# A change to a kernel

A Trainium2 kernel in raw Bass. Each change is traced through the code before it is run; then its result is given, and at the end why.

## The inputs

From the reference program:

~~~python
D_MODEL = 1024
BATCH = 1
SEQ = 512
DEPTH = 2
N_MIXERS = 2
N_RWKV = (DEPTH + N_MIXERS - 1) // N_MIXERS
N_MLA = DEPTH // N_MIXERS
NORM_EPS = 1e-6
RWKV_HEAD = 64
RWKV_HEADS = D_MODEL // RWKV_HEAD
DECAY_LORA = 64
ICLR_LORA = 64
VRES_LORA = 32
GATE_LORA = 160
GN_EPS = 64e-5
MLA_HEADS = 16
QK_NOPE = 64
QK_ROPE = 32
V_HEAD = 64
Q_LORA = 384
KV_LORA = 256
ROPE_THETA = 10000.0
Q_BLOCK = 128
N_EXPERTS = 16
EXPERT_FF = 1024
EC_CAPACITY = 2
kernel_name = 'hybrid_rwkv7_mla_ecmoe_encoder'
~~~

The reference program's inputs, by name, type and shape:

~~~text
x: float32 [1, 512, 1024]
positions: int32 [1, 512]
norm_mix_g: float32 [2, 1024]
norm_ffn_g: float32 [2, 1024]
rw_mu: float32 [1, 6, 1024]
rw_wr: float32 [1, 1024, 1024]
rw_wk: float32 [1, 1024, 1024]
rw_wv: float32 [1, 1024, 1024]
rw_wo: float32 [1, 1024, 1024]
rw_w0: float32 [1, 2, 1024]
rw_w1: float32 [1, 2, 1024, 64]
rw_w2: float32 [1, 2, 64, 1024]
rw_a0: float32 [1, 2, 1024]
rw_a1: float32 [1, 2, 1024, 64]
rw_a2: float32 [1, 2, 64, 1024]
rw_g1: float32 [1, 1024, 160]
rw_g2: float32 [1, 160, 1024]
rw_kk: float32 [1, 1024]
rw_ka: float32 [1, 1024]
rw_rk: float32 [1, 16, 64]
rw_gn_g: float32 [1, 1024]
rw_gn_b: float32 [1, 1024]
rw_v0: float32 [0, 1024]
rw_v1: float32 [0, 1024, 32]
rw_v2: float32 [0, 32, 1024]
mla_w_in: float32 [1, 1024, 672]
mla_q_norm_g: float32 [1, 384]
mla_kv_norm_g: float32 [1, 256]
mla_w_uq: float32 [1, 384, 1536]
mla_w_ukv: float32 [1, 256, 2048]
mla_q_head_g: float32 [1, 96]
mla_k_head_g: float32 [1, 96]
mla_w_o: float32 [1, 1024, 1024]
moe_router: float32 [2, 1024, 16]
moe_w_gate: float32 [2, 16, 1024, 1024]
moe_w_up: float32 [2, 16, 1024, 1024]
moe_w_down: float32 [2, 16, 1024, 1024]
~~~

## The kernel

This version passes the check below. Parts that the changes do not touch are left out, as marked.

~~~python
from contextlib import ExitStack
import numpy as np
import concourse.bass as bass
from concourse import mybir
F32 = mybir.dt.float32
I32 = mybir.dt.int32
ALU = mybir.AluOpType
ACT = mybir.ActivationFunctionType
AX = mybir.AxisListType.X
P = 128
D = 1024
S = 512
NT = S // P
ND = D // P
# ... lines 15 to 33 left out
NE = 16
FF = 1024
CAP = 2 * S // NE
# ... lines 37 to 41 left out
class Jobs:
    def __init__(self, order, count=(0,) * NB):
        self.at, self.count = {}, list(count)
        for name, bank in order:
            self.count[bank] += 1
            self.at[name] = (bank, self.count[bank])
    def __getitem__(self, name):
        return self.at[name]
def trunk(nc, a):
    with ExitStack() as ctx:
        sem = lambda name: ctx.enter_context(nc.semaphore(name))
# ... lines 53 to 63 left out
        def place(start):
            at = [start]
            def take(*shape):
                n = int(np.prod(shape))
                v = arena[:, at[0]:at[0] + n]
                at[0] += n
                assert at[0] <= ARENA, at[0]
# ... lines 71 to 75 left out
            take.at = at
# ... lines 77 to 88 left out
        AFTER_H = common.at[0]
# ... lines 90 to 101 left out
        assert pre.at[0] <= ARENA - (3 * ND * S + 4 * S)
# ... lines 103 to 122 left out
        blocks_at = body.at[0]
        blocks = [[body(2, NT, CH) for _ in range(2)] for _ in range(LEVELS)]
        Um = [body(2, NT, CH) for _ in range(2)]
        inverse_at = body.at[0]
# ... lines 127 to 130 left out
        assert over.at[0] <= body.at[0]
# ... lines 132 to 134 left out
        assert over.at[0] <= blocks_at + LEVELS * 2 * S
# ... lines 136 to 138 left out
        assert body.at[0] <= ARENA - (3 * ND * S + 4 * S), (body.at[0], ARENA - (3 * ND * S + 4 * S))
# ... lines 140 to 150 left out
        rstd4 = tiny(4)
        iota_s = tiny(CAP)
        proj = place(AFTER_H + D)
        wo_sb = proj(ND, D)
        assert proj.at[0] <= RING0
# ... lines 156 to 160 left out
        xeT = moe(ND, 2 * CAP)
        hidT = [moe(ND, CAP) for _ in range(2)]
# ... lines 163 to 167 left out
        pick = moe(NT, 2 * CAP)
        pick_gate = moe(NT, 2 * CAP)
        assert moe.at[0] <= RING0 - CHUNK
        aff = tiny(NT * (NE + 2)).rearrange("p (t e) -> p t e", t=NT)
        slot = tiny(NT * (NE + 2)).rearrange("p (t e) -> p t e", t=NT)
# ... lines 173 to 175 left out
        affT, workT, maskT, cumT = fin(S), fin(S), fin(S), fin(S)
        assert fin.at[0] >= proj.at[0]
        lgT, router_pad, sel, gcol = fin(S), fin(ND, 32), fin(NE), fin(ND)
        top8 = fin(8)
        logit = fin(NT, NE)
        iota_i = fin(CAP).bitcast(I32)
        token_i = fin(NT).bitcast(I32)
        assert fin.at[0] <= RING0 - ND * NE
        router_sb = arena[:, RING0 - ND * NE:RING0].rearrange("p (k n) -> p k n", k=ND)
# ... lines 185 to 190 left out
        assert inp.at[0] <= mla.at[0]
# ... lines 192 to 223 left out
        free = [sem(f"bank_free{b}") for b in range(NB)]
# ... lines 225 to 240 left out
        state_ready = [sem(f"state_ready{d}") for d in range(2)]
        keys_added, corrections_added, parts_added = sem("keys_added"), sem("corrections_added"), sem("parts_added")
        ycen_ready = sem("y_centred")
        ysq_ready = sem("y_squares")
        yvar_ready = sem("y_variance")
        yrstd_ready = sem("y_rstd")
        ynorm_ready = sem("y_normed")
        x_ready = sem("x_ready")
        router_ready = sem("router_ready")
        logit_ready = sem("logit_ready")
        exp_ready = sem("exp_ready")
        aff_ready = sem("aff_ready")
# ... lines 253 to 258 stand in the diff
        crstd_ready = sem("crstd_ready")
        cnorm_ready = sem("cnorm_ready")
        red_ready = sem("angles_reduced")
        trig_ready = sem("trig_ready")
        freq_ready = sem("freq_ready")
        krstd_ready = sem("krstd_ready")
        k_ready = sem("k_ready")
        qksq_ready = sem("qksq_ready")
        qkss_ready = sem("qkss_ready")
        qkrstd_ready = sem("qkrstd_ready")
        qk_ready = sem("qk_ready")
        max_ready = sem("max_ready")
        prob_ready = sem("prob_ready")
        banks = full + free
        norm_sems = banks + [sq_ready, rstd_ready, h_ready]
        inputs_sems = banks + [mix_ready, gate_ready]
        prep_sems = banks + [cols_ready, ksq_ready, knorm_clamped, knorm_root, cum_ready, exps_ready, operands_ready]
# ... lines 276 to 282 stand in the diff
        arrive = sem("arrive")
        arrive_sp = sem("arrive_sp")
        go = {e: sem(f"go_{e}") for e in ("pe", "act", "dve", "sp")}
        ld_x = sem("ld_x")
        ld_x2 = sem("ld_x2")
        ld_gain = [sem(f"ld_gain{n}") for n in range(4)]
        ld_vec = sem("ld_vec")
        ld_lora = sem("ld_lora")
        ld_pair = sem("ld_pair")
        ld_gate = sem("ld_gate")
        y_stored, ld_y = sem("y_stored"), sem("ld_y")
        ld_wo = [sem(f"ld_wo{n}") for n in range(2)]
# ... lines 295 to 307 left out
        ld_rows = [sem(f"ld_rows{n}") for n in range(2)]
        block = ctx.enter_context(nc.Block())
        def meet(eng, name):
            eng.drain().then_inc(arrive_sp if name == "sp" else arrive, 1)
            eng.wait_ge(go[name], 1)
            eng.sem_clear(go[name])
        def meet_pool(pool, used, names=("pe", "act", "dve")):
            pool.drain()
            pool.wait_ge(arrive, 3)
            pool.sem_clear(arrive)
            if "sp" in names:
                pool.wait_ge(arrive_sp, 1)
                pool.sem_clear(arrive_sp)
            numbers = sorted(s.num for s in used)
            while numbers:
                n = 1
                while n < len(numbers) and numbers[n] == numbers[0] + n:
                    n += 1
                pool.sem_clear(range(numbers[0], numbers[0] + n))
                numbers = numbers[n:]
            for n in names:
                pool.sem_inc(go[n], 1)
# ... lines 330 to 338 left out
        def job_read(eng, jobs, name):
            b, n = jobs[name]
            eng.wait_ge(free[b], n)
        norm_jobs = Jobs([(k, k) for k in range(ND)])
# ... lines 343 to 353 left out
        def norm_pool(pool):
# ... lines 355 to 357 left out
            nc.gpsimd.tensor_tensor(rstd4, ssum, mhalf[:, 0:4], ALU.pow).then_inc(rstd_ready, 1)
        def norm_dve(dve, n):
            dve.wait_ge(ld_gain[n], 16)
            dve.wait_ge(rstd_ready, 1)
            for t in range(NT):
                nc.vector.scalar_tensor_tensor(h_tok[:, t, :], x_sb[:, t, :], rstd4[:, t:t + 1], gain_row,
# ... lines 364 to 375 left out
        pre_jobs = Jobs([("cols", 0), ("w", 1), ("a", 2), ("ga", 3), ("gb", 4)])
# ... lines 377 to 430 left out
        half = [slice(n * CH, (n + 1) * CH) for n in range(2)]
# ... lines 432 to 470 left out
        order = []
        for u in range(NPAIR):
            order += [(("LR", 0, h, u), 2 + h) for h in range(2)] + [(("L", h, u), 6 + h) for h in range(2)]
            order += [(("LR", 1, h, u), 4 + h) for h in range(2)]
            order += [(("bonus", u), 6), (("vt", u), 7), (("at0", u), 0), (("bt0", u), 1)]
            order += [(("MR", 0, h, u), 2 + h) for h in range(2)]
            order += [(("kt0", u), 6), (("at1", u), 7), (("bt1", u), 0), (("kt1", u), 1)]
            order += [(("MR", 1, h, u), 4 + h) for h in range(2)]
            more = u < NPAIR - 1
            for piece in FILL[:4] if more else []:
                order += prep_jobs(piece, u)
            order += [(("yT", u), 7)] if u else []
            order += [(("x0", 0, u), 6), (("x0", 1, u), 7)]
            order += prep_jobs(FILL[4], u) if more else []
            for lv in range(LEVELS):
                order += [(("X", lv, d, u), 2 * d) for d in range(2)]
                if lv < LAST:
                    order += [(("T", lv, d, u), 2 * d) for d in range(2)]
                order += [(("U", lv, d, u), {0: (4, 0), LAST: (0, 4)}.get(lv, (4, 5))[d]) for d in range(2)]
            order += [(("PQ", d, h, u), 2 * d + h) for d in range(2) for h in range(2)]
            order += [(("N", d, u), 4 + d) for d in range(2)]
            order += [(("ZM", d, p, u), 2 * d + p) for d in range(2) for p in range(2)]
            order += [(("v", u), 7)] if more else []
            order += [(("g", u), 6), (("y", 0, u), 0), (("y", 1, u), 1)]
        rj = Jobs(order + [(("yT", NPAIR), 7)])
# ... lines 496 to 498 left out
        pj = Jobs(alone + [(("v", 0), 6)])
        def bc(v, *shape):
            return v.to_broadcast(list(shape))
# ... lines 502 to 504 left out
        token = lambda c: slice(c * CH, (c + 1) * CH)
# ... lines 506 to 553 left out
        def prep_cols(dve, pair):
            nc.vector.tensor_copy(pc.unsqueeze(2), cols.rearrange("p (g q) -> p g q", q=ND)[:, :, bass.ds(pair, 1)])
# ... lines 556 to 558 left out
        def prep_dve(dve, piece, jb, u, par):
# ... lines 560 to 599 left out
            if piece[0] == "ops" and 2 in piece[2]:
# ... lines 601 to 605 left out
                nc.vector.tensor_copy(end_dec[par][:, d, :].unsqueeze(2), end)
# ... lines 607 to 630 left out
        def across(pe, kind, st, d, u):
            bs = [open_job(pe, rj, (kind, d, h, u)) for h in range(2)]
            for m in range(NT):
                for p in range(2):
                    c = 2 * m + p
                    last = [nc.tensor.matmul(bs[h][half[p], m * P:(m + 1) * P], st[half[h], token(c)],
# ... lines 637 to 645 left out
        def inverse_step(pe, name, there, lands, st, mv):
            open_job(pe, rj, name)
            v = two_banks(name)
            for m in range(NT):
                for h in range(2):
                    for p in range(2):
                        q = swapped(p, h, there)
                        last = nc.tensor.matmul(v[swapped(p, h, lands), h, token(m)], st(q, h, m), mv(q, h, m), start=True, stop=True)
            last.then_inc(full[rj[name][0]], 1)
        def within(pe, name, w, st, mv):
            b = open_job(pe, rj, name)
            for h in range(2):
                for m in range(NT):
                    for p in range(2):
                        o = (h * NT + m) * w
                        last = nc.tensor.matmul(b[half[p], o:o + w], st(half[p], h, m), mv(half[p], h, m), start=True, stop=True)
            last.then_inc(full[rj[name][0]], 1)
        def pairs_pe(pe):
            for u in range(NPAIR):
# ... lines 665 to 763 left out
                for d in range(2):
                    job_read(pe, rj, ("U", LEVELS - 1, d, u))
                    job_read(pe, rj, ("x0", d, u))
                    job_read(pe, rj, (f"at{d}", u))
# ... lines 768 to 825 left out
                def out_part(mv, st, first):
                    for h in range(2):
                        for m in range(NT):
                            for q in half:
                                last = nc.tensor.matmul(ys[h][q, token(m)], st(q, h, m), mv(q, h, m), start=(first and m == 0),
# ... lines 831 to 955 left out
        def pairs_pool(pool):
            for u in range(NPAIR):
                def take_blocks(lv, d):
                    nc.gpsimd.tensor_tensor(blocks[lv][d].rearrange("p h m j -> p (h m) j"), LRB[d].rearrange("p h m a j -> p (h m) a j")[:, :, 0, :],
                                            bc(level_mask[:, lv, :].unsqueeze(1), P, 2 * NT, CH), ALU.mult).then_inc(blocks_ready, 1)
                for d in range(2):
# ... lines 962 to 965 left out
                    nc.gpsimd.tensor_tensor(Um[d].rearrange("p h m j -> p (h m) j"), blocks[0][d].rearrange("p h m j -> p (h m) j"),
                                            bc(eye.unsqueeze(1), P, 2 * NT, CH), ALU.add).then_inc(blocks_ready, 1)
# ... lines 968 to 973 left out
        def y_centre(dve):
# ... lines 975 to 978 left out
            nc.vector.tensor_tensor(y3, y3, bc(stat.unsqueeze(2), P, 8, HEAD), ALU.subtract).then_inc(ycen_ready, 1)
# ... lines 980 to 982 left out
        def y_scale(dve, n):
            dve.wait_ge(yrstd_ready, n)
            nc.vector.tensor_tensor(ysq.rearrange("p (g v) -> p g v", v=HEAD), y3, bc(rstd8.unsqueeze(2), P, 8, HEAD), ALU.mult).then_inc(ynorm_ready, 1)
# ... lines 986 to 997 left out
        def pairs_dve(dve):
            for u in range(NPAIR):
                more = u < NPAIR - 1
                def masked(kind, d, dst):
                    for h in range(2):
                        name = (kind, d, h, u)
                        b = job_full(dve, rj, name)
                        nc.vector.tensor_tensor(dst[:, h, :, 0:2, :].rearrange("p m a j -> p m (a j)"), b[:, :].rearrange("p (m x) -> p m x", m=NT),
                                                bc(strict_incl[d].rearrange("p a j -> p (a j)").unsqueeze(1), P, NT, P), ALU.mult).then_inc(free[rj[name][0]], 1)
# ... lines 1007 to 1009 left out
                for h in range(2):
                    name = ("L", h, u)
                    b = job_full(dve, rj, name)
                    nc.vector.tensor_tensor(Tm[:, h].rearrange("p d (m j) -> p d m j", j=CH), b[:, :].rearrange("p (d m j) -> p d m j", d=2, j=CH),
                                            bc(lower4.unsqueeze(2), P, 2, NT, CH), ALU.mult).then_inc(free[rj[name][0]], 1)
# ... lines 1015 to 1023 left out
                for lv in range(LEVELS):
                    for d in range(2):
                        name = ("X", lv, d, u)
                        job_full(dve, rj, name)
                        nc.vector.tensor_tensor(Xm[d].rearrange("p (h m) j -> p h m j", h=2), two_banks(name).rearrange("p h (m j) -> p h m j", j=CH),
                                                bc(eye.unsqueeze(1).unsqueeze(1), P, 2, NT, CH), ALU.add).then_inc(free[rj[name][0]], 1)
# ... lines 1030 to 1050 left out
                for d in range(2):
                    for p in range(2):
                        name = ("ZM", d, p, u)
                        b = job_full(dve, rj, name)[:, :].rearrange("p (m a j) -> p m a j", m=NT, a=2)
                        nc.vector.tensor_tensor(ZM[d][:, p, :, 1, :], b[:, :, 1, :], bc(eye.unsqueeze(1), P, NT, CH), ALU.add)
# ... lines 1056 to 1078 left out
        order = []
        for t in range(NT):
            order += [(("out", t, z), (2 * t + z) % 4) for z in range(2)]
            order += [(("tr", t, i), 4 + i) for i in range(2)] + [(("lg", t), 6 + t % 2)]
        order += [("sel", 0), ("at", 1), ("st", 2)]
        ojs = [Jobs(order, rj.count), Jobs(order)]
        tile = lambda t: slice(t * P, (t + 1) * P)
        def out_pe(pe, n):
            oj = ojs[n]
            pe.wait_ge(ld_wo[n], 16)
            def out(t, z, ks=range(ND)):
                b = open_job(pe, oj, ("out", t, z)) if 0 in ks else ps[oj[("out", t, z)][0]]
# ... lines 1091 to 1093 left out
                if ND - 1 in ks:
                    last.then_inc(full[oj[("out", t, z)][0]], 1)
            def turn_x(t):
                pe.wait_ge(x_ready, t + 1)
                for i in range(2):
                    b = open_job(pe, oj, ("tr", t, i))
# ... lines 1100 to 1102 left out
            def logits(t):
                for i in range(2):
                    job_read(pe, oj, ("tr", t, i))
                b = open_job(pe, oj, ("lg", t))
                for k in range(ND):
                    g = slice(k % 4 * 32, k % 4 * 32 + 32)
# ... lines 1109 to 1111 left out
            def select(t):
                job_read(pe, oj, ("lg", t))
                b = open_job(pe, oj, "sel")
                last = nc.tensor.matmul(b[:, t * NE:(t + 1) * NE], lgT[:, tile(t)], sel, start=True, stop=True)
                if t == NT - 1:
                    last.then_inc(full[oj["sel"][0]], 1)
# ... lines 1118 to 1141 left out
            b = open_job(pe, oj, "at")
            for t in range(NT):
                last = nc.tensor.transpose(b[0:NE, tile(t)], aff[:, t, 0:NE], ident[:, :])
            last.then_inc(full[oj["at"][0]], 1)
            pe.wait_ge(slot_ready, 1)
            b = open_job(pe, oj, "st")
            for t in range(NT):
                last = nc.tensor.transpose(b[:, t * NE:(t + 1) * NE], cumT[0:NE, tile(t)], ident[0:NE, 0:NE])
            last.then_inc(full[oj["st"][0]], 1)
        def out_act(act, n):
            oj = ojs[n]
# ... lines 1153 to 1155 left out
            def turned(t):
                b = job_full(act, oj, ("tr", t, 0))
                nc.scalar.copy(hT[:, 0:4, tile(t)], b[:, :].rearrange("p (k s) -> p k s", k=4)).then_inc(free[4], 1)
            def scaled(t):
                act.wait_ge(h_ready, t + 1)
                nc.scalar.activation(h_tok[:, t, :], h_tok[:, t, :], ACT.Copy, scale=rstd4[:, t:t + 1]).then_inc(h_done[n], 1)
            def logits(t):
                b = job_full(act, oj, ("lg", t))
# ... lines 1164 to 1175 left out
        def out_pool(pool, layer):
            pool.wait_ge(ld_router[layer], 16)
            pool.wait_ge(ld_gcol[layer], 16)
            nc.gpsimd.memset(router_pad[:, :, NE:32], 0.0)
            nc.gpsimd.tensor_tensor(router_pad[:, :, 0:NE], router_sb, gcol.unsqueeze(2).to_broadcast([P, ND, NE]), ALU.mult)
            nc.gpsimd.tensor_tensor(sel, ident[:, 0:NE], ident[:, 32:32 + NE], ALU.add)
            for g in (2, 3):
                pool.drain()
                nc.gpsimd.tensor_tensor(sel, sel, ident[:, 32 * g:32 * g + NE], ALU.add)
            pool.drain().then_inc(router_ready, 1)
            pool.wait_ge(ld_gain[2 * layer + 1], 16)
            for t in range(NT):
# ... lines 1188 to 1190 left out
                nc.gpsimd.tensor_tensor(rstd4[:, t:t + 1], ssum[:, t:t + 1], mhalf[:, 0:1], ALU.pow).then_inc(rstd_ready, 1)
                if t == NT - 1:
                    nc.gpsimd.iota(iota_i, [[1, CAP]], base=0, channel_multiplier=0)
                    nc.gpsimd.iota(token_i, [[P, NT]], base=0, channel_multiplier=1)
                    nc.gpsimd.memset(slot[:, :, NE:NE + 2], -1.0)
                    nc.gpsimd.memset(aff[:, :, NE:NE + 2], 0.0)
                    pool.drain().then_inc(iota_ready, 1)
                for h in range(2):
                    o = slice(h * 512, (h + 1) * 512)
# ... lines 1200 to 1202 left out
        def out_dve(dve, n):
            oj = ojs[n]
            if n == 0:
                dve.wait_ge(ld_x2, 16 * NT)
            def added(t, z):
                b = job_full(dve, oj, ("out", t, z))
                xs = x_sb[:, t, z * 512:(z + 1) * 512]
                nc.vector.tensor_tensor(xs, xs, b[:, :], ALU.add).then_inc(free[oj[("out", t, z)][0]], 1)
                if z:
                    dve.drain().then_inc(x_ready, 1)
            def turned(t):
                b = job_full(dve, oj, ("tr", t, 1))
# ... lines 1215 to 1224 left out
            v = a["x"][0].rearrange("(t p) d -> p t d", p=P)
            for t in range(NT):
                sp.dma_start(x_sb[:, t, :], v[:, t, :]).then_inc(s, 16)
        def load_gain(sp, n):
            layer, which = divmod(n, 2)
            g = a[("norm_mix_g", "norm_ffn_g")[which]][layer:layer + 1, :]
            sp.dma_start(gain_row, g.to_broadcast([P, D])).then_inc(ld_gain[n], 16)
        def load_router(sp, layer):
            sp.dma_start(router_sb, a["moe_router"][layer].rearrange("(k p) n -> p k n", p=P)).then_inc(ld_router[layer], 16)
            sp.dma_start(gcol, a["norm_ffn_g"][layer].rearrange("(k p) -> p k", p=P), allow_slow_non_contiguous=True).then_inc(ld_gcol[layer], 16)
        def route_dve(dve, layer):
            oj = ojs[layer]
            dve.wait_ge(rstd_ready, NT)
            b = job_full(dve, oj, "sel")
            dve.sem_inc(hT_read[layer], 1)
            lg = logit
            nc.vector.tensor_tensor(lg, b[:, 0:NT * NE].rearrange("p (t e) -> p t e", t=NT), rstd4.unsqueeze(2).to_broadcast([P, NT, NE]), ALU.mult)
            dve.drain()
            nc.vector.tensor_reduce(rmax, lg, AX, ALU.max)
            dve.drain()
            nc.vector.tensor_tensor(logit, lg, rmax.unsqueeze(2).to_broadcast([P, NT, NE]), ALU.subtract).then_inc(logit_ready, 1)
            dve.wait_ge(exp_ready, 1)
            nc.vector.tensor_reduce(rsum_t, logit, AX, ALU.add)
            dve.drain()
            nc.vector.reciprocal(rmax, rsum_t)
            dve.drain()
            nc.vector.tensor_tensor(aff[:, :, 0:NE], logit, rmax.unsqueeze(2).to_broadcast([P, NT, NE]), ALU.mult).then_inc(aff_ready, 1)
            b = job_full(dve, oj, "at")
            nc.vector.tensor_copy(workT[0:NE, :], b[0:NE, :])
            for n in range(CAP // 8):
                dve.drain()
                nc.vector.max(top8[0:NE, :], workT[0:NE, :])
                dve.drain()
                nc.vector.match_replace(workT[0:NE, :], top8[0:NE, :], workT[0:NE, :], -1.0)
            dve.drain()
            nc.vector.tensor_scalar(maskT[0:NE, :], workT[0:NE, :], 0.0, None, ALU.is_lt)
            dve.drain()
            nc.vector.tensor_tensor_scan(cumT[0:NE, :], maskT[0:NE, :], maskT[0:NE, :], 0.0, ALU.add, ALU.max)
            dve.drain()
            nc.vector.tensor_tensor(cumT[0:NE, :], cumT[0:NE, :], maskT[0:NE, :], ALU.mult)
            dve.drain()
            nc.vector.tensor_scalar(cumT[0:NE, :], cumT[0:NE, :], -1.0, None, ALU.add).then_inc(slot_ready, 1)
            dve.wait_ge(iota_ready, 1)
            nc.vector.tensor_copy(iota_s, iota_i)
            nc.vector.tensor_copy(token_f, token_i)
            b = job_full(dve, oj, "st")
            nc.vector.tensor_copy(slot[:, :, 0:NE], b[:, 0:NT * NE].rearrange("p (t e) -> p t e", t=NT))
# ... lines 1272 to 1283 stand in the diff
        for i in range(PAIRS):
            order += [(("rows", i), 2), (("x", i, 0), 0), (("x", i, 1), 1), (("comb", i), 2)]
# ... lines 1286 to 1315 stand in the diff
                    g = i * CPP + c
                    arrived(pe, layer, g)
                    b = open_job(pe, xj, name) if c % 2 == 0 else ps[xj[name][0]]
                    for k in range(4):
                        for z in range(2):
                            last = nc.tensor.matmul(b[z * CAP:(z + 1) * CAP, :], st[:, k, :],
                                                    ring[g % RING][:, k, z * 512:(z + 1) * 512],
                                                    start=(c % 2 == 0 and k == 0), stop=(c % 2 == 1 and k == 3))
                    last.then_inc(full[xj[name][0]] if c % 2 else chunk_used[layer], 1)
                def up_to_hidden(name, e, c):
                    for h in range(2):
                        chunk_into(name, c + h, xeT[:, 4 * h:4 * h + 4, e * CAP:(e + 1) * CAP])
                def down(e, h):
                    chunk_into(("down", i, e), 8 + 2 * e + h, hidT[e][:, 4 * h:4 * h + 4, :])
                def turn_hidden(e):
                    pe.wait_ge(hid_ready, 2 * i + e + 1)
                    b = open_job(pe, xj, ("hid", i, e))
                    for k in range(4):
                        last = nc.tensor.transpose(b[:, k * P:(k + 1) * P], hid[e][:, k * P:(k + 1) * P], ident[:, :])
                    last.then_inc(full[7], 1)
                for z in range(2):
                    job_read(pe, xj, ("x", i, z))
                up_to_hidden(("gate", i, 0), 0, 0)
                up_to_hidden(("up", i, 0), 0, 2)
                up_to_hidden(("gate", i, 1), 1, 4)
# ... lines 1341 to 1347 stand in the diff
                down(0, 1)
                job_read(pe, xj, ("hid", i, 1))
                down(1, 0)
                down(1, 1)
                job_read(pe, xj, ("comb", i))
                if i < PAIRS - 1:
                    gather_pe(pe, i + 1, layer)
                for e in range(2):
                    job_read(pe, xj, ("down", i, e))
                for j in range(8):
                    t, z = divmod(j, 2)
# ... lines 1359 to 1365 stand in the diff
                    nc.scalar.copy(xeT[:, 4 * z:4 * z + 4, :].rearrange("p k s -> p (k s)"), b[:, :]).then_inc(free[z], 1)
                for e in range(2):
                    b = job_full(act, xj, ("gate", i, e))
                    if e:
                        act.wait_ge(hid_ready, 2 * i + 1)
                    nc.scalar.activation(th, b[:, :], ACT.Tanh, scale=0.5).then_inc(tanh_ready, 1)
                for e in range(2):
                    b = job_full(act, xj, ("hid", i, e))
                    nc.scalar.copy(hidT[e].rearrange("p (z k) s -> p k z s", z=2),
                                   b[:, :].rearrange("p (k z s) -> p k z s", k=4, z=2)).then_inc(free[7], 1)
                for e in range(2):
                    b = job_full(act, xj, ("down", i, e))
                    for z in range(2):
# ... lines 1379 to 1391 stand in the diff
            rows(0)
            for i in range(PAIRS):
                b = job_full(dve, xj, ("comb", i))
                nc.vector.tensor_copy(combT, b[:, :]).then_inc(free[2], 1)
                for e in range(2):
                    dve.wait_ge(tanh_ready, 2 * i + e + 1)
                    nc.vector.scalar_tensor_tensor(th, th, 1.0, ps[3][:, :], ALU.add, ALU.mult).then_inc(free[3], 1)
                    dve.drain()
                    b = job_full(dve, xj, ("up", i, e))
                    nc.vector.scalar_tensor_tensor(hid[e].rearrange("p (k q) -> p q k", k=4), th.rearrange("p (q k) -> p q k", k=4), 0.5,
                                                   b[:, :].rearrange("p (q k) -> p q k", k=4), ALU.mult, ALU.mult).then_inc(free[4], 1)
# ... lines 1403 to 1409 stand in the diff
                    t, z = divmod(j, 2)
                    b = job_full(dve, xj, ("add", i, j))
                    xs = x_sb[:, t, z * 512:(z + 1) * 512]
                    nc.vector.tensor_tensor(xs, xs, b[:, :], ALU.add).then_inc(free[COMB[j]], 1)
        def load_chunk(sp, layer, g):
            i, c = divmod(g, CPP)
            e, r = divmod(c, 4) if c < 8 else ((c - 8) // 2, 4 + c % 2)
            w, h = (("moe_w_gate", 0), ("moe_w_gate", 1), ("moe_w_up", 0), ("moe_w_up", 1), ("moe_w_down", 0), ("moe_w_down", 1))[r]
# ... lines 1418 to 1423 stand in the diff
                sp.wait_ge(full[xj[name][0]], xj[name][1])
            else:
                sp.wait_ge(chunk_used[layer], i * (CPP // 2) + c // 2 + 1)
        def load_experts(sp, layer):
            if layer == 0:
                sp.wait_ge(ydone_ready, NPAIR)
            for g in range(3):
                load_chunk(sp, layer, g)
            rows = h_dram.rearrange("(t p) d -> p t d", p=P)
            for t in range(NT):
                if t == NT - 1:
                    if layer == 0:
                        job_full(sp, ojs[0], ("out", NT - 1, 1))
                    load_chunk(sp, layer, 3)
                    load_chunk(sp, layer, 4)
                sp.wait_ge(h_done[layer], t + 1)
                sp.dma_start(rows[:, t, :], h_tok[:, t, :]).then_inc(h_stored[layer], 16)
            load_chunk(sp, layer, 5)
            load_chunk(sp, layer, 6)
            sp.wait_ge(hT_read[layer], 1)
# ... lines 1444 to 1451 stand in the diff
                chunk_read(sp, layer, g - RING)
                load_chunk(sp, layer, g)
        CB = [(t, z) for t in range(NT) for z in range(2)]
        NC = (QL + KVL) // P
        mj = Jobs([(x, n) for n, x in enumerate(CB)] + [("cols", 0)] + [(("cT", j), j + 1) for j in range(NC)])
        def mla_in_pe(pe):
            pe.wait_ge(ld_win, 16)
            for t, z in CB:
                w = 512 if z == 0 else QL + KVL + ROPE - 512
                b = open_job(pe, mj, (t, z))
                for k in range(ND):
                    last = nc.tensor.matmul(b[:, 0:w], hT[:, k, t * P:(t + 1) * P], win_sb[:, k, z * 512:z * 512 + w],
                                            start=(k == 0), stop=(k == ND - 1))
# ... lines 1465 to 1503 left out
        def mla_in_dve(dve):
# ... lines 1505 to 1508 left out
            nc.vector.tensor_tensor(red, pos_f.unsqueeze(2).to_broadcast([P, NT, HALF]), freq.unsqueeze(1).to_broadcast([P, NT, HALF]), ALU.mult)
# ... lines 1510 to 1542 left out
            nc.vector.tensor_tensor(k_rope, raw, head_gain[:, 1, NOPE:].unsqueeze(1).to_broadcast([P, NT, ROPE]), ALU.mult)
# ... lines 1544 to 1549 left out
        def number(names):
            return Jobs([(x, n % NB) for n, x in enumerate(names)])
# ... lines 1552 to 1597 left out
        def keys_sum_dve(dve, u):
# ... lines 1599 to 1601 left out
            nc.vector.tensor_tensor(kss.rearrange("p (t h) -> p t h", h=2), kss.rearrange("p (t h) -> p t h", h=2),
                                    krope_ss.unsqueeze(2).to_broadcast([P, NT, 2]), ALU.add).then_inc(qkss_ready, 1)
        def keys_scale_dve(dve, jobs, u):
            job_read(dve, jobs, ("kv", u, 1))
            dve.wait_ge(krstd_ready, u + 1)
            nc.vector.tensor_tensor(k_tok[:, :, 0:NOPE], k_tok[:, :, 0:NOPE], krstd.unsqueeze(2).to_broadcast([P, 8, NOPE]), ALU.mult)
            for h in range(2):
                nc.vector.tensor_tensor(k_tok[:, :, NOPE:].rearrange("p (t h) c -> p t h c", h=2)[:, :, h, :], k_rope,
                                        krstd.rearrange("p (t h) -> p t h", h=2)[:, :, h:h + 1].to_broadcast([P, NT, ROPE]), ALU.mult)
# ... lines 1611 to 1623 left out
        def queries_dve(dve, jobs, u):
# ... lines 1625 to 1628 left out
            nc.vector.tensor_tensor(x, x, head_gain[:, 0, NOPE:].unsqueeze(1).to_broadcast([P, 8, ROPE]), ALU.mult)
# ... lines 1630 to 1779 left out
        def _(pool):
# ... lines 1781 to 1785 left out
            everyone = ("pe", "act", "dve", "sp")
            meet_pool(pool, [])
            norm_pool(pool)
            meet_pool(pool, norm_sems)
            meet_pool(pool, inputs_sems, everyone)
            masks_pool(pool)
            meet_pool(pool, [consts_ready])
            meet_pool(pool, prep_sems, everyone)
            pairs_pool(pool)
            y_rstd(pool, NPAIR)
            for layer in range(2):
                if layer == 1:
                    norm_pool(pool)
                    meet_pool(pool, norm_sems)
                    mla_in_pool(pool)
                    meet_pool(pool, mla_in_sems, everyone)
                    attn_first_pool(pool)
                    meet_pool(pool, heads_sems, everyone)
# ... lines 1804 to 1816 stand in the diff
            norm_pe(pe)
            meet(pe, "pe")
            pre_pe(pe)
            meet(pe, "pe")
            meet(pe, "pe")
            first_pe(pe)
            meet(pe, "pe")
            pairs_pe(pe)
            for layer in range(2):
                if layer == 1:
                    norm_pe(pe)
                    meet(pe, "pe")
                    mla_in_pe(pe)
                    meet(pe, "pe")
                    attn_first_pe(pe)
                    meet(pe, "pe")
# ... lines 1833 to 1839 stand in the diff
        @block.scalar
        def _(act):
            meet(act, "act")
            norm_act(act, True)
            meet(act, "act")
            pre_act(act)
            meet(act, "act")
            meet(act, "act")
            first_act(act)
            meet(act, "act")
            pairs_act(act)
            last_y_act(act)
            for layer in range(2):
                if layer == 1:
                    norm_act(act, False)
                    meet(act, "act")
                    mla_in_act(act)
                    meet(act, "act")
                    attn_first_act(act)
                    meet(act, "act")
# ... lines 1860 to 1867 stand in the diff
        def _(dve):
            meet(dve, "dve")
            norm_dve(dve, 0)
            meet(dve, "dve")
            pre_dve(dve)
            meet(dve, "dve")
            masks_dve(dve)
            meet(dve, "dve")
            first_dve(dve)
            meet(dve, "dve")
            pairs_dve(dve)
            last_y_dve(dve)
            for layer in range(2):
                if layer == 1:
                    norm_dve(dve, 2)
                    meet(dve, "dve")
                    mla_in_dve(dve)
                    meet(dve, "dve")
                    attn_first_dve(dve)
                    meet(dve, "dve")
# ... lines 1888 to 1896 stand in the diff
        def _(sp):
            load_x(sp, ld_x)
            load_gain(sp, 0)
            for dst, w, swap in ((w1_sb, "rw_w1", 0), (a1_sb, "rw_a1", 1)):
                for e in range(2):
                    sp.dma_start(dst[:, :, half[e ^ swap]], a[w][0, e].rearrange("(k p) n -> p k n", p=P)).then_inc(ld_lora, 16)
            for lo, hi in ((0, GATE // 2), (GATE // 2, GATE)):
                sp.dma_start(g1_sb[:, :, lo:hi], a["rw_g1"][0].rearrange("(k p) n -> p k n", p=P)[:, :, lo:hi]).then_inc(ld_lora, 16)
            rows = [(V_MU, a["rw_mu"][0].rearrange("g (k p) -> (g k) p", p=P), 6), (V_KK, a["rw_kk"][0].rearrange("(k p) -> k p", p=P), 1),
                    (V_KA, a["rw_ka"][0].rearrange("(k p) -> k p", p=P), 1), (V_W0, a["rw_w0"][0].rearrange("g (k p) -> (g k) p", p=P), 2),
                    (V_A0, a["rw_a0"][0].rearrange("g (k p) -> (g k) p", p=P), 2), (V_GNG, a["rw_gn_g"][0].rearrange("(k p) -> k p", p=P), 1),
                    (V_GNB, a["rw_gn_b"][0].rearrange("(k p) -> k p", p=P), 1), (V_RK, a["rw_rk"][0].rearrange("(k u) j -> k (u j)", u=2), 1)]
            for at, src, n in rows:
                sp.dma_start(vec_rows[at * ND:(at + n) * ND, :], src).then_inc(ld_vec, 16)
# ... lines 1911 to 1942 left out
            sp.dma_start(head_gain[:, 0, :], a["mla_q_head_g"][0:1, :].to_broadcast([P, QK])).then_inc(ld_mla, 16)
            sp.dma_start(head_gain[:, 1, :], a["mla_k_head_g"][0:1, :].to_broadcast([P, QK])).then_inc(ld_mla, 16)
# ... lines 1945 to 1947 left out
            attn_loads(sp, 0)
            meet(sp, "sp")
            sp.dma_start(wo_sb, wo[1]).then_inc(ld_wo[1], 16)
            load_gain(sp, 3)
            meet(sp, "sp")
            attn_loads(sp, 1)
            for u in range(NPAIR - 2):
                sp.wait_ge(full[aj[("q", u, 1)][0]], aj[("q", u, 1)][1])
                attn_loads(sp, u + 2)
            meet(sp, "sp")
            sp.wait_ge(ld_pair2, 32 * NPAIR)
            load_router(sp, 1)
# ... lines 1960 to 1966 stand in the diff
        'rw_w2', 'rw_a0', 'rw_a1', 'rw_a2', 'rw_g1', 'rw_g2', 'rw_kk', 'rw_ka', 'rw_rk', 'rw_gn_g', 'rw_gn_b',
        'mla_w_in', 'mla_q_norm_g', 'mla_kv_norm_g', 'mla_w_uq', 'mla_w_ukv', 'mla_q_head_g', 'mla_k_head_g',
        'mla_w_o', 'moe_router', 'moe_w_gate', 'moe_w_up', 'moe_w_down']
def kernel(**inputs):
    import concourse.bacc as bacc
    from concourse.bass_utils import run_bass_kernel_spmd
    nc = bacc.Bacc("TRN2", target_bir_lowering=False, num_devices=1)
    arrays, args = {}, {}
    for name in _INS:
        arrays[f"in_{name}"] = np.ascontiguousarray(inputs[name])
        args[name] = nc.dram_tensor(f"in_{name}", arrays[f"in_{name}"].shape, mybir.dt.from_np(arrays[f"in_{name}"].dtype),
                                    kind="ExternalInput").ap()
# ... lines 1979 to 1982 left out
~~~

## The check

Each version is built for the chip and then run in the instruction-level simulator with its race detector on. The run must end, and the outputs must be finite and agree with the reference within bounds. A version can fail by a data race, a semaphore race, a deadlock, NaN or inf, wrong values, a read of memory that it has not written, or a refusal by the build. The simulator fills memory that was never written with NaN and refuses most reads of bytes that still belong to an earlier tile.

## Change 1, to the kernel above

~~~diff
--- before.py
+++ after.py
@@ -253,6 +253,7 @@
         slot_ready = sem("slot_ready")
         iota_ready = sem("iota_ready")
         pick_ready = sem("pick_ready")
+        gate_picked = sem("gate_picked")
         tanh_ready = sem("tanh_ready")
         hid_ready = sem("hid_ready")
         css_ready = sem("css_ready")
@@ -276,7 +277,7 @@
         y_sems = [ycen_ready, ysq_ready, yvar_ready, yrstd_ready, ynorm_ready, ydone_ready]
         pairs_sems = prep_sems + y_sems + [blocks_ready, keys_added, corrections_added, parts_added] + chain_ready + state_ready
         route_sems = banks + [sq_ready, rstd_ready, h_ready, x_ready, router_ready, logit_ready, exp_ready, aff_ready, slot_ready, iota_ready]
-        moe_sems = banks + [pick_ready, tanh_ready, hid_ready]
+        moe_sems = banks + [gate_picked, pick_ready, tanh_ready, hid_ready]
         mla_in_sems = banks + [css_ready, crstd_ready, cnorm_ready, red_ready, trig_ready, freq_ready]
         heads_sems = banks + [ksq_ready, qkss_ready, krstd_ready, k_ready, qksq_ready, qkrstd_ready, qk_ready]
         attn_sems = heads_sems + [max_ready, prob_ready]
@@ -1272,12 +1273,16 @@
             dve.drain().then_inc(routed[layer], 1)
             picks(dve, 0)
         def picks(dve, first):
-            for t in range(NT):
-                for e in range(2):
-                    o = slice(e * CAP, (e + 1) * CAP)
-                    at = slot[:, t, first + e:first + e + 1]
-                    nc.vector.tensor_scalar(pick[:, t, o], iota_s, at, None, ALU.is_equal)
-                    nc.vector.tensor_scalar(pick_gate[:, t, o], iota_s, at, aff[:, t, first + e:first + e + 1], ALU.is_equal, ALU.mult)
+            for gated in range(2):
+                for t in range(NT):
+                    for e in range(2):
+                        o = slice(e * CAP, (e + 1) * CAP)
+                        at = slot[:, t, first + e:first + e + 1]
+                        if gated:
+                            nc.vector.tensor_scalar(pick_gate[:, t, o], iota_s, at, aff[:, t, first + e:first + e + 1], ALU.is_equal, ALU.mult)
+                        else:
+                            nc.vector.tensor_scalar(pick[:, t, o], iota_s, at, None, ALU.is_equal)
+                dve.drain().then_inc(gate_picked if gated else pick_ready, 1)
         PAIRS = NE // 2
         COMB = [7, 5, 6, 7, 5, 6, 7, 5]
         order = []
@@ -1286,30 +1291,34 @@
             for e in range(2):
                 order += [(("gate", i, e), 3), (("up", i, e), 4), (("hid", i, e), 7), (("down", i, e), 5 + e)]
             order += [(("add", i, j), COMB[j]) for j in range(8)]
-        xj = Jobs(order)
+        xjs = [Jobs(order, oj.count) for oj in ojs]
         h_dram = a["out"][0]
         def arrived(pe, layer, g):
             s = g % RING
             pe.wait_ge(ld_chunk[s], (g // RING + 1 + len(range(s, CPP * PAIRS, RING)) * layer) * 16)
-        def rows_pe(pe, i):
+        def rows_pe(pe, i, layer):
+            xj = xjs[layer]
             pe.wait_ge(pick_ready, i + 1)
             b = open_job(pe, xj, ("rows", i))
             for t in range(NT):
                 last = nc.tensor.matmul(b[:, 0:1], pick[:, t, :], token_f[:, t:t + 1], start=(t == 0), stop=(t == NT - 1))
             last.then_inc(full[2], 1)
         def gather_pe(pe, i, layer):
+            xj = xjs[layer]
             pe.wait_ge(ld_rows[layer], 16 * (i + 1))
             for z in range(2):
                 b = open_job(pe, xj, ("x", i, z))
                 for k in range(4):
                     last = nc.tensor.transpose(b[:, k * P:(k + 1) * P], xe_tok[:, (4 * z + k) * P:(4 * z + k + 1) * P], ident[:, :])
                 last.then_inc(full[z], 1)
+            pe.wait_ge(gate_picked, i + 1)
             b = open_job(pe, xj, ("comb", i))
             for t in range(NT):
                 last = nc.tensor.transpose(b[:, t * P:(t + 1) * P], pick_gate[:, t, :], ident[:, :])
             last.then_inc(full[2], 1)
         def moe_pe(pe, layer):
-            rows_pe(pe, 0)
+            xj = xjs[layer]
+            rows_pe(pe, 0, layer)
             gather_pe(pe, 0, layer)
             for i in range(PAIRS):
                 def chunk_into(name, c, st):
@@ -1341,7 +1350,7 @@
                 turn_hidden(0)
                 up_to_hidden(("up", i, 1), 1, 6)
                 if i < PAIRS - 1:
-                    rows_pe(pe, i + 1)
+                    rows_pe(pe, i + 1, layer)
                 job_read(pe, xj, ("hid", i, 0))
                 down(0, 0)
                 turn_hidden(1)
@@ -1359,7 +1368,8 @@
                     b = open_job(pe, xj, ("add", i, j))
                     nc.tensor.matmul(b[:, :], combT[:, t * P:(t + 1) * P], ye[:, z * 512:(z + 1) * 512],
                                      start=True, stop=True).then_inc(full[COMB[j]], 1)
-        def moe_act(act):
+        def moe_act(act, layer):
+            xj = xjs[layer]
             for i in range(PAIRS):
                 for z in range(2):
                     b = job_full(act, xj, ("x", i, z))
@@ -1379,13 +1389,15 @@
                         nc.scalar.copy(ye[e * CAP:(e + 1) * CAP, z * 512:(z + 1) * 512], b[z * CAP:(z + 1) * CAP, :])
                     act.drain().then_inc(free[5 + e], 1)
         def moe_pool(pool, layer):
+            xj = xjs[layer]
             pool.wait_ge(h_stored[layer], 16 * NT)
             for i in range(PAIRS):
                 job_read(pool, xj, ("rows", i))
                 if i:
                     job_full(pool, xj, ("x", i - 1, 1))
                 nc.gpsimd.indirect_dma_start(xe_tok, None, h_dram, bass.IndirectOffsetOnAxis(ap=row_index, axis=0)).then_inc(ld_rows[layer], 16)
-        def moe_dve(dve):
+        def moe_dve(dve, layer):
+            xj = xjs[layer]
             def rows(i):
                 b = job_full(dve, xj, ("rows", i))
                 nc.vector.tensor_copy(row_index, b[:, 0:1]).then_inc(free[2], 1)
@@ -1403,7 +1415,6 @@
                     dve.drain().then_inc(hid_ready, 1)
                     if e == 0 and i < PAIRS - 1:
                         picks(dve, 2 * i + 2)
-                        dve.drain().then_inc(pick_ready, 1)
                 if i < PAIRS - 1:
                     rows(i + 1)
                 for j in range(8):
@@ -1418,6 +1429,7 @@
             src = a[w][layer][2 * i + e, h * 512:(h + 1) * 512, :].rearrange("(p k) n -> p k n", k=4)
             sp.dma_start(ring[g % RING], src).then_inc(ld_chunk[g % RING], 16)
         def chunk_read(sp, layer, g):
+            xj = xjs[layer]
             i, c = divmod(g, CPP)
             if c % 2:
                 name = (("gate", i, 0), ("up", i, 0), ("gate", i, 1), ("up", i, 1), ("down", i, 0), ("down", i, 1))[c // 2]
@@ -1444,8 +1456,6 @@
             load_chunk(sp, layer, KEPT)
             sp.wait_ge(h_stored[layer], 16 * NT)
             load_chunk(sp, layer, KEPT + 1)
-            if layer == 0:
-                meet(sp, "sp")
             sp.wait_ge(routed[layer], 1)
             load_chunk(sp, layer, KEPT + 2)
             for g in range(RING, CPP * PAIRS):
@@ -1804,13 +1814,9 @@
                     attn_pool(pool)
                     meet_pool(pool, attn_sems, everyone)
                 out_pool(pool, layer)
-                if layer == 0:
-                    meet_pool(pool, route_sems + [x for x in pairs_sems if x not in banks], everyone)
-                else:
-                    meet_pool(pool, route_sems)
                 moe_pool(pool, layer)
                 if layer == 0:
-                    meet_pool(pool, moe_sems, everyone)
+                    meet_pool(pool, moe_sems + [x for x in route_sems + pairs_sems if x not in banks], everyone)
         @block.tensor
         def _(pe):
             meet(pe, "pe")
@@ -1833,7 +1839,6 @@
                     attn_pe(pe)
                     meet(pe, "pe")
                 out_pe(pe, layer)
-                meet(pe, "pe")
                 moe_pe(pe, layer)
                 if layer == 0:
                     meet(pe, "pe")
@@ -1860,8 +1865,7 @@
                     attn_act(act)
                     meet(act, "act")
                 out_act(act, layer)
-                meet(act, "act")
-                moe_act(act)
+                moe_act(act, layer)
                 if layer == 0:
                     meet(act, "act")
         @block.vector
@@ -1888,9 +1892,7 @@
                     attn_dve(dve)
                     meet(dve, "dve")
                 out_dve(dve, layer)
-                meet(dve, "dve")
-                dve.sem_inc(pick_ready, 1)
-                moe_dve(dve)
+                moe_dve(dve, layer)
                 if layer == 0:
                     meet(dve, "dve")
         @block.sync
@@ -1960,7 +1962,7 @@
             load_experts(sp, 1)
             o = a["out"][0].rearrange("(t p) d -> p t d", p=P)
             for t in range(NT):
-                job_read(sp, xj, ("add", PAIRS - 1, 2 * t + 1))
+                job_read(sp, xjs[1], ("add", PAIRS - 1, 2 * t + 1))
                 sp.dma_start(o[:, t, :], x_sb[:, t, :]).then_inc(stored, 16)
             sp.wait_ge(stored, 16 * NT)
 _INS = ['x', 'positions', 'norm_mix_g', 'norm_ffn_g', 'rw_mu', 'rw_wr', 'rw_wk', 'rw_wv', 'rw_wo', 'rw_w0', 'rw_w1',
~~~

### Trace

1. Hunks in order.
- Semaphore list: adds `gate_picked`.
- `moe_sems`: gains `gate_picked`.
- `picks`: split into two passes, `pick` then `pick_gate`; each ends in a drain that increments `pick_ready` or `gate_picked`.
- `xj` becomes `xjs = [Jobs(order, oj.count) for oj in ojs]`, so the bank numbers of the expert phase go on from those of the out/routing phase.
- `rows_pe`, `gather_pe`, `moe_pe`: take `xjs[layer]`; `gather_pe` waits on `gate_picked` before `comb`.
- `moe_act`, `moe_pool`, `moe_dve`, `chunk_read`: take `xjs[layer]`; the old drain that raised `pick_ready` goes.
- `load_experts`: drops `meet(sp, "sp")` for layer 0.
- Pool, PE, ACT, DVE bodies: the barrier between `out_*` and `moe_*` goes, with its clear of `route_sems` (banks among them) and `dve.sem_inc(pick_ready, 1)`. The layer 0 closing clear grows.
- Final store: uses `xjs[1]`.

2. Barrier balance. The removed barrier had one `meet` each in PE, ACT and DVE for both layers, one in SP for layer 0, and one `meet_pool` per layer, with `everyone` only for layer 0. All go together, so `arrive` still gets 3 for each remaining `meet_pool`. No imbalance remains.

3. The closing clear. `moe_sems + [x for x in route_sems + pairs_sems if x not in banks]` holds the banks through `moe_sems`, and every route and pairs semaphore once. Layer 1 begins from zero, as `ojs[1] = Jobs(order)` and its successors expect. This place closes.

4. Pick counts. `route_dve` ends with `picks(dve, 0)`: `pick_ready` = 1, `gate_picked` = 1. In `moe_dve`, trip i with i < 7 calls `picks(dve, 2 * i + 2)`, so trip 0 gives 2 and trip 6 gives 8. PE waits `pick_ready >= i + 1` and `gate_picked >= i + 1` for i = 0..7, highest 8. The increments ride on drains, which the Trainium skill's PSUM page gives as the standalone barrier. `iota_s`, `token_f` and `slot` are written before the drain on `routed`, so `picks` reads finished data. The counts agree.

5. Does the second pass overwrite `pick_gate` while PE still transposes it? For i = 0 the DVE reaches `picks(dve, 2)` after `job_full(dve, xj, ("comb", 0))`, whose increment is on the last transpose. The overwrite is ordered. `pick` is likewise safe, since `rows_pe(0)` precedes `comb` on PE and matmuls complete in program order.

6. Bank numbering. The barrier used to set every `full[b]` and `free[b]` to zero, and `xj` began at 1. Now `xjs[n]` begins at `oj.count[b] + 1`. The increments from the routing phase must therefore amount exactly to `oj.count[b]` on both `full[b]` and `free[b]`. Is each routing job released? The jobs on banks 0 to 3 in one `ojs` order are:
- bank 0: `out` (0,0), (2,0), then `sel`;
- bank 1: `out` (0,1), (2,1), then `at`;
- bank 2: `out` (1,0), (3,0), then `st`;
- bank 3: `out` (1,1), (3,1).

For layer 1 the counts are 3, 3, 3, 2. For layer 0, `rj.count` is added to each.

7. Full side. `select` raises `full` for `sel` at t = NT - 1; `at` and `st` end in `last.then_inc(full[...], 1)`. Three increments stand on banks 0, 1 and 2. The full side agrees.

8. Free side. Each `out` job is released in `added` by `.then_inc(free[oj[("out", t, z)][0]], 1)`: two each on banks 0 to 3. Then `sel`: its reader in `route_dve` is `nc.vector.tensor_tensor(lg, b[:, 0:NT * NE]..., rstd4..., ALU.mult)`, with no `then_inc`. The instruction before it, `dve.sem_inc(hT_read[layer], 1)`, raises another semaphore. For `at`, the reader is `nc.vector.tensor_copy(workT[0:NE, :], b[0:NE, :])`, with no increment. For `st`, it is `nc.vector.tensor_copy(slot[:, :, 0:NE], b[:, 0:NT * NE]...)`, again with none; what follows is a drain on `routed`, then `picks`, whose drains raise only `pick_ready` and `gate_picked`.

So `free[0]`, `free[1]` and `free[2]` each end one short of `oj.count`. Formerly the clear made these three releases unnecessary. The diff adds none of them.

9. Who waits on the missing increment? PE enters `moe_pe` with `rows_pe(pe, 0, layer)`, which runs `b = open_job(pe, xj, ("rows", 0))` on bank 2. The body of `open_job` is in lines left out; its counterpart `job_read` is printed as `eng.wait_ge(free[b], n)` for the job's own release. Reuse of a bank requires the previous job's release, i.e. `free[b] >= n - 1`.

For layer 0, with R = `rj.count[2]`: `out` jobs are R+1 and R+2, `st` is R+3, `("rows", 0)` is R+4. The wait is `free[2] >= R+3`; the semaphore stops at R+2. PE stands here for ever.

10. Does the finding hold even if `open_job` waited less? Suppose the matmul ran. DVE's `rows(0)` would raise `free[2]` to R+3, while Pool's `job_read(pool, xj, ("rows", 0))` waits for R+4. No gather would be issued, `ld_rows` would stay at 0, and PE would stop in `gather_pe`. The printed `job_read` alone leaves the phase stuck.

11. Could another engine supply the release? The hidden remainder of `out_act` and `out_dve` is not visible. The printed readers of `sel`, `at` and `st` are all in `route_dve`, which is whole. With the former clear directly behind it, nothing needed a further release there.

12. The other engines at the stop. DVE waits in `rows(0)` for `full[2]`, ACT for `full[0]` of `("x", 0, 0)`, Pool for `free[2]`. SP loads up to `KEPT + 2` and then waits in `chunk_read` on counts that PE would raise. Everything waits on PE, and no engine can raise `free[2]`.

13. Does a race come earlier? Before the stop, the new accesses are DVE's first `picks`, which stood in `route_dve` already, and SP's `KEPT + 2` load, which still waits on `routed`. PE, ACT and Pool touch no expert buffer. Overlaps of the `moe` and `fin` regions cannot be formed from the printed lines, but the blocked engines do not reach them.

14. Weighing. The barriers, pick counts and clears agree. The continued bank numbering demands releases for `sel`, `at` and `st` that no printed line gives; bank 2 is met first, in layer 0, on every schedule. The forecast is a hang at the first `rows` job of the first expert layer.

Verdict before the run: it deadlocks (chance of passing: 4 in 100).

### Result

The version deadlocked.

~~~text
DeadlockException: Deadlock detected!
simulate(): machine quiescent with 27 timeline(s) still parked — deadlock:
  Core 0: PE waits for ACT, ACT waits for PE.
  Core 0: PE is stuck at I-9278 (Matmult, kernel.py:1304): bank_free2 
~~~

## Trying a fix

Steps 8 and 9 hold: PE's I-9278 at kernel.py:1304 is the `pick`/`token_f` matmul in `rows_pe`, parked on `bank_free2`, where the message is cut. `st` needs its release, as do `sel` and `at` on banks 0 and 1, each at its reader.

~~~diff
--- before.py
+++ after.py
@@ -1240,5 +1240,5 @@
             dve.sem_inc(hT_read[layer], 1)
             lg = logit
-            nc.vector.tensor_tensor(lg, b[:, 0:NT * NE].rearrange("p (t e) -> p t e", t=NT), rstd4.unsqueeze(2).to_broadcast([P, NT, NE]), ALU.mult)
+            nc.vector.tensor_tensor(lg, b[:, 0:NT * NE].rearrange("p (t e) -> p t e", t=NT), rstd4.unsqueeze(2).to_broadcast([P, NT, NE]), ALU.mult).then_inc(free[oj["sel"][0]], 1)
             dve.drain()
             nc.vector.tensor_reduce(rmax, lg, AX, ALU.max)
@@ -1252,5 +1252,5 @@
             nc.vector.tensor_tensor(aff[:, :, 0:NE], logit, rmax.unsqueeze(2).to_broadcast([P, NT, NE]), ALU.mult).then_inc(aff_ready, 1)
             b = job_full(dve, oj, "at")
-            nc.vector.tensor_copy(workT[0:NE, :], b[0:NE, :])
+            nc.vector.tensor_copy(workT[0:NE, :], b[0:NE, :]).then_inc(free[oj["at"][0]], 1)
             for n in range(CAP // 8):
                 dve.drain()
@@ -1270,5 +1270,5 @@
             nc.vector.tensor_copy(token_f, token_i)
             b = job_full(dve, oj, "st")
-            nc.vector.tensor_copy(slot[:, :, 0:NE], b[:, 0:NT * NE].rearrange("p (t e) -> p t e", t=NT))
+            nc.vector.tensor_copy(slot[:, :, 0:NE], b[:, 0:NT * NE].rearrange("p (t e) -> p t e", t=NT)).then_inc(free[oj["st"][0]], 1)
             dve.drain().then_inc(routed[layer], 1)
             picks(dve, 0)
~~~

Each routing phase now raises `free[0]`, `free[1]` and `free[2]` three times and `free[3]` twice, exactly the counts from which `xjs` goes on. The increments ride on the reads, so PE cannot reuse a bank early. Later releases on these banks follow PE's waits. The risk is an overlap of routing and expert buffers in unprinted lines, which the hang hid; `routed`, `h_stored` and the row chain should order those accesses, so a pass is likely. Chance of passing: 85 in 100.

The patched version passed the check.

The run confirms that the three releases clear the stop and the check reported no second fault behind it; the patched version was not run on a chip. The patch cures the fault and gives up no part of the change: each increment sits on the read that empties its bank. The forecast's open risk, overlapping buffers in unprinted lines, brought no reported race. No run tested the `sel` and `at` releases alone; the need for them follows from the count, since `job_read(pe, xj, ("x", i, z))` waits on banks 0 and 1 for a number that includes them.

## Why change 1 failed

A bank's next writer waits until every earlier job on that bank has been released; `open_job`, whose body is left out, makes that wait, as the stop on `bank_free2` bears out, and the `Jobs` numbering gives its count. Before the change, `meet_pool` zeroed the banks and `Jobs(order)` restarted at 1, so the bare reads owed nothing.

A chip would hang too: the Trainium skill's page on hangs lists unsatisfiable semaphore waits as a cause.

The trace in hindsight. Step 8 decided it by listing the readers of `sel`, `at` and `st` without a release; step 9 turned that into a wait that bank 2 could not meet.

Step 9 rested on the unprinted `open_job`, and step 11 on unseen parts of `out_act` and `out_dve`. The stop at `bank_free2` settles both for bank 2. Step 10's fallback through `job_read` was therefore not needed. Step 13 left region overlaps open; the deadlock could not settle them, but the patched version ran to the end with the race detector on and no race reported. The shortages on banks 0 and 1 were the same fault; the patched version releases both.

To carry over. When a barrier that clears bank semaphores is removed and job numbers run on from the earlier phase, count releases per bank against jobs per bank, above all for the last jobs before the old clear, whose readers may never have released anything.
